# A change to a kernel

A Trainium2 kernel in raw Bass. Each change is traced through the code before it is run; then its result is given, and at the end why.

## The inputs

From the reference program:

~~~python
D_MODEL = 2048
BATCH = 1
SEQ = 256
DEPTH = 1
EPS = 1e-6
N_BRANCH = 3
BRANCH_WIDTH = D_MODEL // 4
SGU_GROUPS = 8
SGU_GROUP_DIM = BRANCH_WIDTH // SGU_GROUPS
SGU_CHUNK = 128
MOBA_HEADS = 8
MOBA_HEAD_DIM = BRANCH_WIDTH // MOBA_HEADS
MOBA_BLOCK = 256
MOBA_TOPK = 3
MOBA_QBLOCK = 64
POOL_WINDOWS = (2, 4, 8, 16)
POOL_GROUPS = 4
POOL_GROUP_DIM = BRANCH_WIDTH // POOL_GROUPS
IN_SPLIT_POINTS = tuple(BRANCH_WIDTH * i for i in range(1, 7))
IN_WIDTH = 6 * BRANCH_WIDTH + N_BRANCH * D_MODEL
D_FF = 11 * D_MODEL // 4
CONV_WIDTH = 3
N_MOD = 6
_first_inputs = first_inputs
_narrow_inputs = first_inputs
N_META = 16
MLA_HEADS = 16
Q_LORA = 512
KV_LORA = 512
QK_NOPE = 128
QK_ROPE = 64
V_HEAD = 128
ROPE_THETA = 10000.0
Q_BLOCK = 128
SSM_WIDTH = 1024
SSM_GROUP = 16
SSM_GROUPS = SSM_WIDTH // SSM_GROUP
SSM_STATE = 64
DT_MIN = 1e-3
DT_MAX = 1e-1
N_BRANCH_2 = 2
D_FF_2 = -(-8 * D_MODEL // (3 * 256)) * 256
OFF_Q = Q_LORA
OFF_KV = OFF_Q + KV_LORA
def setup_inputs(seed=0):
    out = dict(first_inputs(seed))
    for name, value in second_inputs(seed + 1).items():
        if name != "x":
            out[name + "_2"] = value
    return out
def setup_inputs(seed=0):
    import zlib
    import numpy as np
    out = dict(_drawn_inputs(seed))
    spreads = {}
    factors = {'meta_tokens_2': 8.0,
     'norm_mix_2': 8.0,
     'w_in_2': 4.114,
     'norm_q_2': 8.0,
     'w_q_up_2': 8.0,
     'norm_kv_2': 8.0,
     'w_kv_up_2': 7.282,
     'w_attn_proj_2': 7.275,
     'ssm_lambda_re_2': 64.0,
     'ssm_lambda_im_2': 64.0,
     'ssm_log_step_2': 64.0,
     'ssm_b_re_2': 64.0,
     'ssm_b_im_2': 64.0,
     'ssm_c_re_2': 64.0,
     'ssm_c_im_2': 64.0,
     'ssm_d_2': 5.05,
     'w_glu_val_2': 4.436,
     'w_glu_gate_2': 8.0,
     'w_out_2': 3.797,
     'norm_ffn_2': 64.0,
     'norm_final_2': 7.662}
    for name, (base, spread) in spreads.items():
        noise = np.random.default_rng([zlib.crc32(name.encode()), seed]).standard_normal(out[name].shape)
        drawn = base * np.exp(spread * noise) if base else spread * noise
        out[name] = __import__('jax').numpy.asarray(drawn.astype(out[name].dtype))
    for name, factor in factors.items():
        out[name] = (out[name] * factor).astype(out[name].dtype)
    return out
~~~

## The kernel

This version passes the check below. Parts that the changes do not touch are left out, as marked.

~~~python
from contextlib import ExitStack, contextmanager
import numpy as np
import concourse.bass as bass
from concourse import mybir
F32 = mybir.dt.float32
F32R = mybir.dt.float32r
ALU = mybir.AluOpType
ACT = mybir.ActivationFunctionType
AX = mybir.AxisListType
P = 128
D = 2048
KD = D // P
S = 256
TT = S // P
# ... lines 15 to 17 left out
C = 512
GK = 4
BW = 512
NMOD = 6
FF = 5632
KF = FF // P
FC = FF // 256
# ... lines 25 to 44 left out
CH_DOWN2 = CH_DOWN1 + 4 + 4 + 8 + 4 + 8 + 4 + FC
CH_OUT2 = CH_DOWN2 - FC - 4
# ... lines 47 to 55 stand in the diff
DOWN_TILES = [4] * 8 + [3] * 4
G_IN1, G_MERGE, G_OUT1, G_UP, G_DOWN = 72, 12, 16, 88, 48
G_IN2, G_HEADS, G_PROJ, G_GLU, G_OUT2 = 48, 16, 16, 16, 16
N_GROUPS = G_IN1 + G_MERGE + G_OUT1 + G_UP + G_DOWN + G_IN2 + G_HEADS + G_PROJ + G_GLU + G_OUT2 + G_UP + G_DOWN
# ... lines 60 to 65 stand in the diff
    @property
    def n(self):
        if self.i is None:
            return self.base + self.k
        return self.i * self.per + (self.base + self.k)
    @property
    def slot(self):
        return self.base + self.k
    def on_bank(self, b):
        if self.i is None:
            return (self.base + self.k + 1 - b) // 2
        return self.i * (self.per // 2) + (self.base + self.k + 1 - b) // 2
    def early(self, n):
        return self.i is None and self.base + self.k < n
    def add(self, n=1):
        self.k += n
@contextmanager
def engine_loop(eng, times, *tallies):
    with eng.Fori(0, times) as i:
        for t, per in tallies:
            t.base, t.k, t.i, t.per = t.base + t.k, 0, i, per
        yield i
        for t, per in tallies:
            assert t.k == per, [(a.k, b) for a, b in tallies]
    for t, per in tallies:
        t.base, t.k, t.i = t.base + per * times, 0, None
class Chain:
    def __init__(self, eng, sem):
        self.eng, self.sem, self.t = eng, sem, Tally()
# ... lines 95 to 98 left out
def block_program(nc, a, out):
    with ExitStack() as ctx:
# ... lines 101 to 107 left out
        def sem(name):
            if name not in sems:
                sems[name] = ctx.enter_context(nc.semaphore(name))
            return sems[name]
        raw = at("w_raw", [P, 4, GK, C], 0)
# ... lines 113 to 122 left out
        wconv = small("conv_taps", [P, FC, 4, 4])
        mcol = small("mod_cols", [P, (NMOD - 2) * D // P])
        ones = small("ones", [P, 1])
        cond = small("cond", [P, KD])
        ssq = small("sumsq", [P, 8])
        rstd = small("rstd", [P, 8])
# ... lines 129 to 138 left out
        def u(name, shape, kb, dt=F32):
            return at(name, shape, U + kb, dt)
        ada1 = [u(f"ada1_{j}", [P, GK, C], 104 + 8 * j) for j in range(2)]
# ... lines 142 to 146 left out
        modr3 = u("mod_rows3", [D // P, P], 75.5)
        X0 = 64 - U
        h1T = [u("h1T_hi", [P, KD, S], 0, F32R), u("h1T_lo", [P, KD, S], 16, F32R)]
# ... lines 150 to 158 stand in the diff
        yp = u("pool_y", [P, 4, S], 88)
        sgug = u("sgu_g", [P, BW], 92)
# ... lines 161 to 240 left out
        tp = [ctx.enter_context(nc.psum_tensor(f"tp{i}", [P, C], F32)) for i in range(2)]
        ms = [ctx.enter_context(nc.psum_tensor(f"ms{i}", [P, C], F32)) for i in range(2)]
        block = ctx.enter_context(nc.Block())
# ... lines 244 to 249 stand in the diff
        tp_full, tp_hi = sem("tp_full"), sem("tp_hi")
        tp_free = [sem("tp_free0"), sem("tp_free1")]
        vt = brow[:].rearrange("p a b -> p (a b)")[:, 0:8 * NCH].rearrange("p (r q c) -> p r q c", r=2, q=4)
        sqj = brow[:, 0]
        gcol, gmix = mcol[:, 0:KD], mcol[:, KD:2 * KD]
# ... lines 255 to 262 stand in the diff
        def bank(n):
            return acc[n % 2]
        @block.sync
        def _(sp):
            def load(slot, src):
# ... lines 268 to 293 stand in the diff
                    sp.dma_start(a["g1_dram"][n], gs1[n % 2][:]).then_inc(g1_saved[n % 2], 16)
            for s in range(G_MERGE):
                sp.wait_ge(pe_used, G_IN1 + s + 1)
# ... lines 297 to 303 left out
            for s in range(G_OUT1):
                g_ = G_IN1 + G_MERGE + s
                sp.wait_ge(pe_used, g_ + 1)
                load(s % 4, a["w_stream"][g_ + 4])
                if s + 2 < A_OUT:
                    sp.wait_ge(mod_used, A_IN + s + 1)
                    load_ada(ada2, s % 2, a["ada_stream"][N_FRONT + A_IN + s + 2])
            def stream(g0, g1):
                with sp.Fori(0, (g1 - g0) // 4) as i:
                    for j in range(4):
                        sp.wait_ge(pe_used, i * 4 + (g0 + j + 1))
                        load(j, row(a["w_stream"], i * 4 + (g0 + j + 4)))
            def one(g_):
                sp.wait_ge(pe_used, g_ + 1)
# ... lines 318 to 385 left out
        def _(pool):
# ... lines 387 to 389 left out
            def fetch(name, dst, src):
                pool.dma_start(dst, src).then_inc(sem("ld_" + name), 16)
            def bc(row):
                return row.partition_broadcast(P)
            def rsqrt_mean(width, parts):
                pool.wait_ge(sem("ssq"), norms.n + 1)
# ... lines 396 to 400 left out
                pool.sem_inc(sem("rstd"), 1)
            chain(g.memset(mhalf[:], -0.5))
# ... lines 403 to 411 stand in the diff
            fetch("small", ssmd[:], a["ssm_d"])
            fetch("tril", tril[:], a["tril"])
            rsqrt_mean(D, [(P, 0, 2)])
            def bias_row(n):
# ... lines 416 to 422 stand in the diff
            fetch("pool_c", poolm[:], a["pool_m"])
# ... lines 424 to 435 left out
            def save_mod(count, src, n0, n1):
                pool.wait_ge(sem("mod_rows"), count)
                pool.dma_start(a["mod_dram"][n0:n1].rearrange("a (b p) -> (a b) p", p=P), src).then_inc(sem("mod_saved"), 16)
            def gate_back(i):
# ... lines 440 to 444 left out
                else:
# ... lines 446 to 452 stand in the diff
            pool.wait_ge(sem("y3_lo"), 4)
            fetch("x", x[:], a["x"].rearrange("(t p) d -> p t d", p=P))
            def rsqrt_chunks(so_far):
# ... lines 456 to 464 left out
                pool.sem_inc(sem("rstd"), 1)
# ... lines 466 to 469 left out
            def roots(so_far, sums, n):
# ... lines 471 to 473 left out
                def root(o, src):
                    chain(g.tensor_scalar(o, src, 1.0 / D, EPS, ALU.mult, ALU.add))
                    chain(g.tensor_tensor(o, o, mhalf[:, 0:2], ALU.pow))
                    pool.sem_inc(sem("rstd"), 1)
# ... lines 478 to 483 left out
                pool.wait_ge(sem("sums"), 4 * n - 2)
                add(r2, sums[:, :, 0], sums[:, :, 1])
                for c in (2, 3):
                    pool.wait_ge(sem("sums"), 4 * n - 3 + c)
# ... lines 488 to 491 left out
            pool.wait_ge(sem("mod_rows"), 1)
# ... lines 493 to 501 left out
            pool.wait_ge(sem("ssq"), norms.n + 1)
# ... lines 503 to 509 left out
            pool.sem_inc(sem("rstd"), 1)
# ... lines 511 to 657 left out
            for n in range(8):
                if n >= 2:
                    pool.wait_ge(sem("g_used"), n - 1)
                if n == 4:
                    pool.wait_ge(pe_used, G_BEFORE_HEADS + G_HEADS + G_PROJ)
# ... lines 663 to 665 left out
            pool.wait_ge(pe_used, N_GROUPS - G_DOWN)
# ... lines 667 to 669 left out
        def _(act):
            chain = Chain(act, sem("act_chain"))
            m, rounds, his = Tally(), Tally(), Tally()
            sc = nc.scalar
# ... lines 674 to 680 stand in the diff
                act.wait_ge(tp_full, rounds.n + 1)
                sc.activation(dst, tp[rounds.slot % 2][:, 0:w], ACT.Copy).then_inc(tp_hi, 1)
                rounds.add()
            def turns_hi(dst, n):
                for k in range(n // 2):
                    turn_hi(dst[:, 2 * k:2 * k + 2, :].rearrange("p a b -> p (a b)"))
            def squares(src, junk, where, cs, more=False):
                for k, c in enumerate(cs):
                    ins = sc.activation(junk(k), src(k), ACT.Square, accum_out=ssq[:where, c:c + 1])
                    if k < len(cs) - 1 or more:
                        chain(ins)
                return ins
# ... lines 693 to 702 stand in the diff
                    if m.n >= 4 * BRANCH + 6 and m.n % 4 == 2 and m.n < 4 * (BRANCH + 12) + 6:
                        gate((m.n - 6) // 4 - BRANCH)
            def gate(n):
                act.wait_ge(acc_free, BRANCH + n + 1)
# ... lines 707 to 712 left out
            def copy_round(r, dst, w):
                act.wait_ge(tp_full, r + 1)
                sc.activation(dst, tp[r % 2][:, 0:w], ACT.Copy).then_inc(tp_free[r % 2], 1)
            def hi_round(r, dst):
                act.wait_ge(tp_full, r + 1)
                sc.activation(dst, tp[r % 2][:], ACT.Copy).then_inc(tp_hi, 1)
            def pool_out(r):
                act.wait_ge(sem("pool_y"), r + 1)
                for q in range(2):
                    k = 2 * r + q
# ... lines 723 to 745 stand in the diff
                act.wait_ge(sem("max"), units.n + 1)
                s, f = units.slot % 2, units.slot % 4
                sc.activation(sct[:, s, 0:w], sct[:, s, 0:w], ACT.Exp, bias=nmax[:, f:f + 1],
                              accum_out=rsum[:, f:f + 1]).then_inc(sem("exp"), 1)
                units.add()
            def qk_copy(hp):
                r = R1[f"qk{hp}"]
                act.wait_ge(tp_full, r + 1)
                q = qkT[:, hp % 2].rearrange("p a b -> p (a b)")
                sc.activation(q[:, 0:S], tp[r % 2][:, 0:S], ACT.Copy, scale=SCALE1)
                sc.activation(q[:, S:2 * S], tp[r % 2][:, S:2 * S], ACT.Copy).then_inc(tp_free[r % 2], 1)
            for hp in range(4):
                b = 4 * BRANCH + 10 * hp
                to(b + 2)
                qk_copy(hp)
# ... lines 761 to 778 stand in the diff
                to(G_IN1 + 3 * n + 6)
# ... lines 780 to 789 left out
            def bank_squares(n, ready):
                act.wait_ge(pe_used, ready)
# ... lines 792 to 794 left out
            def x_squares(sums, n, new):
# ... lines 796 to 798 left out
                act.sem_inc(sem("sums"), 1)
            def normed(y, n, new, root):
                act.wait_ge(sem("x_new"), new)
                act.wait_ge(sem("rstd"), root)
# ... lines 803 to 805 left out
            def hi_mod(n):
                for k in range(2 * n, 2 * n + 2):
                    act.wait_ge(tp_full, rounds.n + 1)
                    for q in range(2):
                        kk = 2 * k + q
                        ins = sc.activation(h2T[0][:, kk], tp[rounds.slot % 2][:, q * S:(q + 1) * S], ACT.Identity,
                                            scale=scol2[:, 0, kk:kk + 1], bias=mcol[:, KD + kk:KD + kk + 1])
                    ins.then_inc(tp_hi, 1)
                    rounds.add()
            def hi_gain(dst, col, n, off=0):
                for k in range(2 * n, 2 * n + 2):
                    act.wait_ge(tp_full, rounds.n + 1)
                    for q in range(2):
                        kk = 2 * k + q
                        ins = sc.activation(dst[:, kk, off:off + S], tp[rounds.slot % 2][:, q * S:(q + 1) * S], ACT.Copy,
                                            scale=col[:, kk:kk + 1])
# ... lines 822 to 832 left out
            act.wait_ge(sem("mod_cols"), 3)
# ... lines 834 to 845 left out
            def up1(c, last=False):
# ... lines 847 to 849 left out
                for f in range(4):
                    ins = sc.activation(zc[:, f], bank(upc.slot)[:].rearrange("p a (b s) -> p (a b) s", s=S)[:, f],
                                        ACT.Identity, scale=wconv[:, bass.ds(c, 1), f, 2:3].rearrange("p a b -> p (a b)"),
                                        bias=wconv[:, bass.ds(c, 1), f, 3:4].rearrange("p a b -> p (a b)"))
# ... lines 854 to 888 left out
                        act.sem_inc(sem("ssq"), 1)
# ... lines 890 to 913 left out
            squares(lambda k: qlat[:, k], lambda k: latsq[:], P, (0, 1)).then_inc(sem("ssq"), 1)
            act.wait_ge(sem("lat"), 2)
            act.wait_ge(sem("ssq"), SSQ_LAT)
            squares(lambda k: kvlat[:, k], lambda k: latsq[:], P, (3, 4), True)
            squares(lambda k: kvlat[:META, 2], lambda k: latsq[:META, :], META, (5,)).then_inc(sem("ssq"), 1)
# ... lines 919 to 1069 left out
            act.wait_ge(sem("rstd"), NORMS_X3 + 1)
            sc.activation(fin[:, 1], fin[:, 1], ACT.Copy, scale=rstd[:, 1:2]).then_inc(sem("fin1"), 1)
        @block.vector
        def _(dve):
            chain = Chain(dve, sem("dve_chain"))
            m, chunks, rounds, los, norms = Tally(), Tally(), Tally(), Tally(), Tally()
            v = nc.vector
            def split():
                s = m.slot
                dve.wait_ge(hi_made, m.n + 1)
                v.tensor_tensor(wlo[:, s % 4], raw[:, s % 4], whi[:, s % 4].bitcast(F32), ALU.subtract).then_inc(lo_made, 1)
                m.add()
            def finish(n=4):
                for _ in range(n):
                    split()
                dve.wait_ge(pe_used, m.n - 2)
# ... lines 1086 to 1088 left out
            def turn_lo(lo, hi, w=2 * S):
                dve.wait_ge(tp_hi, los.n + 1)
                v.tensor_tensor(lo, tp[rounds.slot % 2][:, 0:w], hi.bitcast(F32), ALU.subtract).then_inc(tp_free[rounds.slot % 2], 1)
                los.add()
                rounds.add()
            def turns_lo(dst, n):
                for k in range(n // 2):
                    lo, hi = (d[:, 2 * k:2 * k + 2, :].rearrange("p a b -> p (a b)") for d in (dst[1], dst[0]))
                    turn_lo(lo, hi)
            def turn_copy(parts):
                dve.wait_ge(tp_full, rounds.n + 1)
# ... lines 1100 to 1102 left out
                ins.then_inc(tp_free[rounds.slot % 2], 1)
                rounds.add()
            def turned():
                for b in range(2):
                    dve.wait_ge(tp_free[b], rounds.on_bank(b))
            def rstd_wait():
                dve.wait_ge(sem("rstd"), norms.n + 1)
# ... lines 1110 to 1134 stand in the diff
                dve.wait_ge(ada_in[b], (adas.on_bank(b) + 1) * 16)
                for q in range(GK):
                    k = g * GK + q
# ... lines 1138 to 1141 left out
                dve.sem_inc(mod_used, 1)
                if g == GK - 1:
                    dve.sem_inc(mod_acc, 1)
# ... lines 1145 to 1151 stand in the diff
                o = pg[:, c] if n < 0 else gs1[n % 2][:]
# ... lines 1153 to 1163 stand in the diff
                dve.wait_ge(tp_full, r + 1)
                chain(v.tensor_tensor(mcol[:, 4 * j:4 * j + 4], mcol[:, 4 * j:4 * j + 4], tp[r % 2][:, 0:4], ALU.add))
                dve.sem_inc(tp_free[r % 2], 1)
            def lo_round(r, lo, hi):
                dve.wait_ge(tp_hi, los.n + 1)
                v.tensor_tensor(lo, tp[r % 2][:], hi.bitcast(F32), ALU.subtract).then_inc(tp_free[r % 2], 1)
                los.add()
            def mod_bias(c0, c1, total):
                dve.wait_ge(mod_sum, total)
                v.tensor_tensor(mcol[:, c0:c1], mcol[:, c0:c1], ms[0][:, 0:c1 - c0], ALU.add).then_inc(sem("mod_cols"), 1)
            def pooled(r):
                dve.wait_ge(sem("pooled"), r + 1)
                v.tensor_copy(pooledT[:, 2 * r:2 * r + 2].rearrange("p a b -> p (a b)"), ms[0][:]).then_inc(sem("pooledT"), 1)
            def pool_lo(r):
# ... lines 1178 to 1184 stand in the diff
            dve.wait_ge(sem("p_act"), 1)
            for t in range(TT):
                chain(v.reduce_sum(ssq[:, 6 + t:7 + t], pg[:, V_, t], AX.X))
# ... lines 1188 to 1201 stand in the diff
                o = pg[:, V_, t].rearrange("p (g d) -> p g d", g=8)
                chain(v.tensor_tensor(o, ms[t][:].rearrange("p (g d) -> p g d", g=8),
# ... lines 1204 to 1220 stand in the diff
                s, f = units.slot % 2, units.slot % 4
                chain(v.scalar_tensor_tensor(sct[:, s, 0:w], a_, scale, b_, ALU.mult, ALU.add))
# ... lines 1223 to 1225 left out
            def pair_lo(hp):
                dve.wait_ge(sem("y3_hi"), hp + 1)
                v.tensor_tensor(y3T[1][:, 1, hp], ms[1][:, 0:S], y3T[0][:, 1, hp].bitcast(F32), ALU.subtract).then_inc(sem("y3_lo"), 1)
            slopes = [2.0 ** (-(8.0 / HEADS1) * (h + 1)) for h in range(HEADS1)]
            dve.wait_ge(sem("ld_dist"), 16)
            for hp in range(4):
                b = 4 * BRANCH + 10 * hp
                for n in range(4):
# ... lines 1234 to 1241 stand in the diff
                        pair_lo(hp - 1)
                    to(b + 5 + 2 * n)
                    f = u_ % 4
# ... lines 1245 to 1255 stand in the diff
                f = outs.slot % 4
                dve.wait_ge(sem("exp"), 16 + outs.n + 1)
# ... lines 1258 to 1264 left out
            for i in range(G_MERGE):
# ... lines 1266 to 1269 left out
                dve.wait_ge(pe_used, G_IN1 + i + 1)
# ... lines 1271 to 1296 left out
            def lo_mod(n):
                for k in range(2 * n, 2 * n + 2):
                    dve.wait_ge(tp_hi, los.n + 1)
                    for q in range(2):
                        kk = 2 * k + q
# ... lines 1302 to 1308 left out
            def lo_gain(lo, hi, col, n, off=0):
                for k in range(2 * n, 2 * n + 2):
                    dve.wait_ge(tp_hi, los.n + 1)
                    for q in range(2):
                        kk = 2 * k + q
# ... lines 1314 to 1334 left out
                        dve.wait_ge(sem("mod_cols"), 2)
                        dve.wait_ge(sem("ld_cols"), 16)
                        v.scalar_tensor_tensor(scol2[:, 0], mcol[:, 2 * KD:3 * KD], 1.0, scol2[:, 1], ALU.add, ALU.mult).then_inc(sem("mod_cols"), 1)
# ... lines 1338 to 1393 left out
            dve.sem_inc(sem("mod_rows"), 1)
# ... lines 1395 to 1405 left out
                        dve.wait_ge(sem("rstd"), R_META)
# ... lines 1407 to 1489 left out
            lr, li, stp, mag, phi, kk, sn, cs, t9, t10 = (scol[:, j] for j in (0, 1, 3, 4, 5, 6, 7, 8, 9, 10))
# ... lines 1491 to 1588 left out
            def scale(j, n):
# ... lines 1590 to 1721 left out
        def _(pe):
            m, chunks, rounds = Tally(), Tally(), Tally()
            mm, tr = nc.tensor.matmul, nc.tensor.transpose
# ... lines 1725 to 1773 left out
            def turn(blocks):
                if not rounds.early(2):
                    pe.wait_ge(tp_free[rounds.slot % 2], rounds.on_bank(rounds.slot % 2))
                t = tp[rounds.slot % 2]
                for src, c in blocks:
                    n = src.shape[0]
                    w = int(np.prod(src.shape[1:]))
                    ins = tr(t[0:w, c:c + n], src, ident[0:n, 0:n])
                ins.then_inc(tp_full, 1)
                rounds.add()
            def turns(src, n):
                for k in range(n // 2):
                    turn([(src[:, t, (2 * k + q) * P:(2 * k + q + 1) * P], q * S + t * P) for q in range(2) for t in range(TT)])
            def turned():
# ... lines 1788 to 1815 stand in the diff
                    for q in range(GK):
                        k = g * GK + q
# ... lines 1818 to 1823 stand in the diff
                    if g == 0:
                        begin_chunk()
                    rows_group(bank(chunks.slot - 1), h1T, g)
            def copied(r):
                pe.wait_ge(tp_free[r % 2], r // 2 + 1)
            def ring(name):
                r = rounds.n
                assert R1[name] == r, (name, r)
                pe.wait_ge(tp_free[r % 2], rounds.on_bank(r % 2))
                return tp[r % 2]
            def product(j):
                t = ring(f"mod{j}")
                pe.wait_ge(mod_acc, sums.n + 1)
                for f in range(4):
                    ins = mm(t[:, f:f + 1], macc1[j % 2][:, f * P:(f + 1) * P], ones[:], start=True, stop=True)
                ins.then_inc(tp_full, 1)
                rounds.add()
                sums.add()
            def mod_product(macc, col):
                pe.wait_ge(mod_acc, sums.n + 1)
# ... lines 1844 to 1855 left out
            def pool_y(r):
# ... lines 1857 to 1859 left out
                for q in range(2):
# ... lines 1861 to 1874 stand in the diff
            for t in range(TT):
# ... lines 1876 to 1900 stand in the diff
                turn([(pg[:, Q_ + w_, t, hp * P:(hp + 1) * P], (2 * w_ + t) * P) for w_ in range(2) for t in range(TT)])
            def scores1(hp, n):
                h, qt = divmod(n, 2)
# ... lines 1904 to 1930 left out
            for hp in range(4):
# ... lines 1932 to 1935 left out
                qk_turn(hp)
# ... lines 1937 to 1967 stand in the diff
                pe.wait_ge(sem("merged"), n + 1)
                for k in range(2 * n, 2 * n + 2):
                    turn([(merged[:, t, (2 * k + q) * P:(2 * k + q + 1) * P], q * S + t * P) for q in range(2) for t in range(TT)])
# ... lines 1971 to 2020 left out
            pe.wait_ge(sem("mod_cols"), 4)
# ... lines 2022 to 2264 left out
                    pe.wait_ge(sem("rstd"), NORMS_X3)
# ... lines 2266 to 2274 left out
def kernel(**inputs):
# ... lines 2276 to 2321 left out
    w_ada = np.concatenate([g["w_ada"][:, D:2 * D], g["w_ada"][:, :D], g["w_ada"][:, 2 * D:]], 1)
    b_ada = g["b_ada"].reshape(-1)
    feed = {"w_stream": np.stack(stream), "ada_stream": np.stack(groups(w_ada))}
# ... lines 2325 to 2334 stand in the diff
    feed["norm_ffn"], feed["norm_final"] = g["norm_ffn_2"].reshape(KD, P).T, f["norm_final_2"]
    feed["meta"] = f["meta_tokens_2"]
    taps = np.concatenate([g["w_conv"], g["b_conv"][None]], 0).reshape(4, 2, FC, 2, P)
# ... lines 2338 to 2372 left out
    feed["rope_cols"] = np.stack([np.tile(np.cos(angT), (4, 1)),
                                  np.tile(np.concatenate([-np.sin(angT), np.sin(angT)]), (2, 1))], 1).astype(one)
    feed["eyek"] = np.concatenate([np.tile(np.eye(32, dtype=one), (4, 1)), np.zeros((P, P - 32), one)], 1)
    nc = bacc.Bacc("TRN2", target_bir_lowering=False, num_devices=1)
    feed = {k: np.ascontiguousarray(v) for k, v in feed.items()}
# ... lines 2378 to 2389 left out
~~~

## The check

Each version is built for the chip and then run in the instruction-level simulator with its race detector on. The run must end, and the outputs must be finite and agree with the reference within bounds. A version can fail by a data race, a semaphore race, a deadlock, NaN or inf, wrong values, a read of memory that it has not written, or a refusal by the build. The simulator fills memory that was never written with NaN and refuses most reads of bytes that still belong to an earlier tile.

## Change 1, to the kernel above

~~~diff
--- before.py
+++ after.py
@@ -47,9 +47,11 @@
 R_OUT1, R_META, R_DOWN1, NORMS_X3 = 3, 5, 6, 10
 BRANCH = 6
 V_, U_, Z_, Q_, K_, VA_ = range(BRANCH)
-ROUNDS1 = ["mod0", "ws0", "ws1", "mod1", "sgu0", "sgu1", "mod2", "qk0", "p0", "p1", "mod3", "p2", "p3", "qk1",
-           "p4", "mod4", "p5", "p6", "p7", "qk2", "mod5", "p8", "p9", "p10", "p11", "qk3", "mod6",
-           "p12", "p13", "p14", "mod7", "p15", "mod_rows1", "mod8"]
+ROUNDS1 = ["ws0", "ws1", "mod0", "sgu0", "sgu1", "mod1", "qk0", "mod2", "p0", "p1", "p2", "p3", "qk1", "mod3",
+           "p4", "p5", "p6", "mod4", "p7", "qk2", "mod_rows1", "p8", "p9", "mod5", "p10", "p11", "qk3",
+           "p12", "mod6", "p13", "p14", "p15", "mod7", "mod8"]
+N_EARLY = 8
+SIDE = [8, 9] + list(range(10, 67, 2)) + [67, 68, 70, 71, 72]
 R1 = {n: 8 + i for i, n in enumerate(ROUNDS1)}
 R_MERGE = 8 + len(ROUNDS1)
 CH_GATES2 = 18 + 12 + 4 + FC + 4 + 4
@@ -60,6 +62,7 @@
 G_BEFORE_HEADS = G_IN1 + G_MERGE + G_OUT1 + G_UP + G_DOWN + G_IN2
 N_FRONT = 2 * D // C * (KD // GK)
 A_IN, A_OUT, A_UP = 36, 12, 16
+assert len(SIDE) == A_IN
 class Tally:
     def __init__(self):
         self.base, self.k, self.i, self.per = 0, 0, None, 0
@@ -150,9 +153,10 @@
         pg = u("proj", [P, BRANCH, TT, C], 32)
         gs1 = [u(f"gates_out{j}", [P, TT, C], 56 + 4 * j) for j in range(2)]
         gb1 = [u(f"gates_in{j}", [P, TT, C], 32 + 4 * j) for j in range(3)]
-        h1 = u("h1", [P, TT, D], 56)
+        adaf = [u(f"ada_first{j}", [P, GK, C], 40 + 8 * j) for j in range(4)]
+        xT = u("xT", [P, KD, S], 72)
+        xm = u("x_mod", [P, GK, S], 96)
         tril = u("tril", [P, P], 88)
-        row1, rowT1 = u("row1", [P, 2, D], 32), u("rowT1", [P, D], 48)
         y3T = [u("y3T_hi", [P, 3, 4, S], 64, F32R), u("y3T_lo", [P, 3, 4, S], 76, F32R)]
         wsn = u("sgu_w", [P, 8, P], 56)
         wsT = u("sgu_wT", [P, 8, P], 60)
@@ -244,6 +248,7 @@
         raw_in = [sem(f"raw_in{i}") for i in range(4)]
         ada_used, hi_made, lo_made, pe_used = sem("ada_used"), sem("hi_made"), sem("lo_made"), sem("pe_used")
         ada_in = [sem("ada_in0"), sem("ada_in1")]
+        first_in = [sem(f"first_in{i}") for i in range(4)]
         mod_used, mod_acc, mod_sum = sem("mod_used"), sem("mod_acc"), sem("mod_sum")
         acc_free = sem("acc_free")
         g1_saved = [sem("g1_saved0"), sem("g1_saved1")]
@@ -255,8 +260,10 @@
         wflat = wconv[:].rearrange("p a b c -> p (a b c)")
         metaT = wflat[:, 0:KD * META].rearrange("p (k s) -> p k s", s=META)
         sums2 = wflat[:, 256:264].rearrange("p (t c) -> p t c", c=4)
+        bcol, pcol = wflat[:, 0:2 * KD].rearrange("p (i k) -> p i k", k=KD), wflat[:, 2 * KD:3 * KD]
+        acol, scol1 = wflat[:, 3 * KD:4 * KD], wflat[:, 4 * KD:5 * KD]
         rrow = wconv[:].rearrange("p a b c -> p (a b c)")[:, 0:S]
-        modr1 = wconv[0:2 * D // P].rearrange("p a b c -> p (a b c)")[:, 0:P]
+        modr1 = wconv[0:D // P].rearrange("p a b c -> p (a b c)")[:, 0:P]
         zc = brow[:].rearrange("p a b -> p (a b)").rearrange("p (f s) -> p f s", f=4)
         def cols(t, n, w=C):
             return t[:, :, n * w:(n + 1) * w]
@@ -268,26 +275,33 @@
                 sp.dma_start(raw[:, slot].rearrange("p k c -> p (k c)"), src).then_inc(raw_in[slot], 16)
             def row(t, g):
                 return t[bass.ds(g, 1)].rearrange("g p n -> (g p) n")
-            for j in range(4):
-                load(j, a["ada_stream"][j])
-            with sp.Fori(1, N_FRONT // 4) as i:
-                for j in range(4):
-                    sp.wait_ge(ada_used, (i - 1) * 4 + j + 1)
-                    load(j, row(a["ada_stream"], i * 4 + j))
-            for j in range(4):
-                sp.wait_ge(ada_used, N_FRONT - 3 + j)
-                load(j, a["w_stream"][j])
+            def first(p):
+                c, r = divmod(p, 2 * GK)
+                h, g = divmod(r, GK)
+                if p >= 4:
+                    sp.wait_ge(ada_used, p - 3)
+                sp.dma_start(adaf[p % 4][:].rearrange("p k c -> p (k c)"),
+                             a["ada_stream"][(h * 4 + c) * GK + g]).then_inc(first_in[p % 4], 16)
+            def early(s):
+                if s >= 4:
+                    sp.wait_ge(pe_used, s - 3)
+                load(s % 4, a["w_stream"][s % 2 * 4 + s // 2])
+            for p in range(N_FRONT):
+                first(p)
+                if p >= 7 and p % 4 == 3:
+                    early(p // 4 - 1)
+            early(N_EARLY - 1)
             def load_ada(dst, slot, src):
                 sp.dma_start(dst[slot][:].rearrange("p k c -> p (k c)"), src).then_inc(ada_in[slot], 16)
-            for j in range(2):
-                load_ada(ada1, j, a["ada_stream"][N_FRONT + j])
-            for s in range(G_IN1):
+            for s in range(4, G_IN1):
                 sp.wait_ge(pe_used, s + 1)
                 load(s % 4, a["w_stream"][s + 4])
-                r = s // 2 - 1
-                if s % 2 == 0 and s and r + 2 < A_IN:
-                    sp.wait_ge(mod_used, r + 1)
-                    load_ada(ada1, r % 2, a["ada_stream"][N_FRONT + r + 2])
+                if s in (5, 6):
+                    load_ada(ada1, s - 5, a["ada_stream"][N_FRONT + s - 5])
+                for r in range(A_IN - 2):
+                    if SIDE[r] == s:
+                        sp.wait_ge(mod_used, r + 1)
+                        load_ada(ada1, r % 2, a["ada_stream"][N_FRONT + r + 2])
                 n = s // 4 - BRANCH - 1
                 if s % 4 == 3 and n >= 0:
                     sp.wait_ge(sem("g1_act"), n + 1)
@@ -403,9 +417,9 @@
             g.memset(ones[:], 1.0).then_inc(sem("ones"), 1)
             fetch("cond", cond[:], a["c"])
             fetch("x", x[:], a["x"].rearrange("(t p) d -> p t d", p=P))
-            fetch("rows1", row1[:].rearrange("p a b -> p (a b)"), bc(a["b_ada"][0]))
-            fetch("rows1", rowT1[:], bc(a["g_pre_mix"]))
             fetch("ident", ident[:], a["ident"])
+            fetch("first_cols", bcol, a["b_ada_first"])
+            fetch("first_cols", pcol, a["g_pre_mix"])
             fetch("mcol", mcol[:], a["b_ada_cols"])
             fetch("small", sgub[:], a["sgu_b"])
             fetch("small", pscale[:], a["pool_scale"])
@@ -416,7 +430,7 @@
                 fetch(f"brow{n % 2}", brow[:, n % 2], bc(a["b_in"][0, n * C:(n + 1) * C]))
             bias_row(0)
             bias_row(1)
-            pool.wait_ge(sem("h1"), 8)
+            pool.wait_ge(ada_used, N_FRONT)
             pool.wait_ge(tp_full, 8)
             fetch("sguw", wsn[:], a["sgu_w"])
             fetch("sgug", sgug[:], bc(a["sgu_g"]))
@@ -446,7 +460,7 @@
                     pool.wait_ge(sem("pooledT"), 2)
                     pool.wait_ge(tp_full, R1["sgu1"] + 1)
                 fetch(f"g1_{br}", gb1[br][:], a["g1_dram"][4 * br + n])
-            save_mod(1, modr1, 0, 2)
+            save_mod(1, modr1, 0, 1)
             for i in range(12):
                 gate_back(i)
             pool.wait_ge(sem("mod_saved"), 16)
@@ -674,7 +688,7 @@
             def split():
                 s = m.slot
                 up = 0 if m.i is None else m.i * (m.per // 4)
-                act.wait_ge(raw_in[s % 4], (up + (N_FRONT + s) // 4 + 1) * 16)
+                act.wait_ge(raw_in[s % 4], (up + s // 4 + 1) * 16)
                 sc.activation(whi[:, s % 4], raw[:, s % 4], ACT.Copy).then_inc(hi_made, 1)
                 m.add()
             def turn_hi(dst, w=2 * S):
@@ -693,10 +707,18 @@
             act.wait_ge(sem("ld_cond"), 16)
             sc.activation(cond[:], cond[:], ACT.Silu).then_inc(sem("cond"), 1)
             act.wait_ge(sem("ld_x"), 16)
-            squares(lambda k: x[:, k], lambda k: h1[:, k], P, (0, 1)).then_inc(sem("ssq"), 1)
-            split()
-            split()
-            turns_hi(h1T[0], KD)
+            xflat = xT[:].rearrange("p k s -> p (k s)")
+            squares(lambda k: x[:, k], lambda k: xflat[:, k * D:(k + 1) * D], P, (0, 1)).then_inc(sem("ssq"), 1)
+            for r in range(KD // 2):
+                act.wait_ge(tp_full, r + 1)
+                sc.activation(xflat[:, r * C:(r + 1) * C], tp[r % 2][:], ACT.Copy).then_inc(tp_free[r % 2], 1)
+            for c in range(4):
+                act.wait_ge(sem("mod_evac"), c + 1)
+                for k in range(GK * c, GK * c + GK):
+                    ins = sc.activation(h1T[0][:, k], xT[:, k], ACT.Identity, scale=acol[:, k:k + 1], bias=scol1[:, k:k + 1])
+                ins.then_inc(sem("h1_hi"), 1)
+                split()
+                split()
             def to(s):
                 while m.n <= s:
                     split()
@@ -723,23 +745,23 @@
                     ins = sc.activation(yp[:, k], ms[1][:, q * S:(q + 1) * S], ACT.Copy, scale=pscale[:, k:k + 1])
                 chain(ins)
                 sc.activation(y3T[0][:, 2, 2 * r:2 * r + 2], yp[:, 2 * r:2 * r + 2], ACT.Copy).then_inc(sem("yp_hi"), 1)
-            to(5)
+            to(9)
             gelu(V_)
-            to(9)
+            to(10)
             gelu(U_)
-            to(10)
+            to(12)
             act.wait_ge(sem("v_cent"), 1)
             squares(lambda k: pg[:, V_, k], lambda k: sc1[:].rearrange("p a b -> p (a b)"), P, (0, 1)).then_inc(sem("ssq"), 1)
-            to(11)
+            to(13)
             for r in range(2):
                 copy_round(R1[f"ws{r}"], wsT[:, 4 * r:4 * r + 4].rearrange("p a b -> p (a b)"), C)
-            to(18)
+            to(20)
             for r in range(2):
                 hi_round(R1[f"sgu{r}"], y3T[0][:, 0, 2 * r:2 * r + 2].rearrange("p a b -> p (a b)"))
             act.wait_ge(sem("ld_small"), 48)
-            to(21)
+            to(23)
             pool_out(0)
-            to(24)
+            to(26)
             pool_out(1)
             units = Tally()
             def exps(sct, w):
@@ -761,18 +783,18 @@
                 for n in range(4):
                     w = (n % 2 + 1) * P
                     to(b + 5 + 2 * n)
+                    if (hp, n) == (2, 0):
+                        r = R1["mod_rows1"]
+                        act.wait_ge(tp_full, r + 1)
+                        chain(sc.activation(modr1[0:D // P], tp[r % 2][0:D // P, 0:P], ACT.Copy))
+                        act.sem_inc(tp_free[r % 2], 1)
+                        act.sem_inc(sem("mod_rows"), 1)
                     exps(sc1, w)
                     to(b + 6 + 2 * n)
                     copy_round(R1[f"p{4 * hp + n}"], pT1[:, n % 2, 0:w], w)
                 to(b + 13)
                 act.wait_ge(sem("pv1"), 4 * (hp + 1))
                 sc.activation(y3T[0][:, 1, hp], ms[1][:, 0:S], ACT.Copy).then_inc(sem("y3_hi"), 1)
-            to(70)
-            r = R1["mod_rows1"]
-            act.wait_ge(tp_full, r + 1)
-            chain(sc.activation(modr1[0:2 * D // P], tp[r % 2][0:2 * D // P, 0:P], ACT.Copy))
-            act.sem_inc(tp_free[r % 2], 1)
-            act.sem_inc(sem("mod_rows"), 1)
             to(73)
             rounds.add(R_MERGE - rounds.n)
             for n in range(4):
@@ -1110,25 +1132,29 @@
                 norms.add()
             def scaled(dst, src, c, row, np_=P):
                 return v.scalar_tensor_tensor(dst, src, rstd[:np_, c:c + 1], row, ALU.mult, ALU.mult)
-            dve.wait_ge(sem("ld_rows1"), 32)
-            for n in range(2 * D // C):
-                c = slice(n % 4 * C, (n % 4 + 1) * C)
-                r = row1[:, n // 4, c]
-                dve.wait_ge(ada_used, (n + 1) * 4)
-                chain(v.tensor_tensor(r, ms[n % 2][:], r, ALU.add))
+            rstd_wait()
+            for t in range(TT):
+                v.tensor_scalar(x[:, t], x[:, t], rstd[:, t:t + 1], None, ALU.mult).then_inc(sem("xn"), 1)
+            dve.wait_ge(sem("ld_first_cols"), 32)
+            for c in range(4):
+                dve.wait_ge(ada_used, 2 * GK * (c + 1))
+                k = slice(GK * c, GK * c + GK)
+                v.tensor_tensor(scol1[:, k], ms[c % 2][:, GK:2 * GK], bcol[:, 1, k], ALU.add)
+                chain(v.tensor_tensor(acol[:, k], ms[c % 2][:, 0:GK], bcol[:, 0, k], ALU.add))
+                chain(v.scalar_tensor_tensor(acol[:, k], acol[:, k], 1.0, pcol[:, k], ALU.add, ALU.mult))
                 dve.sem_inc(sem("mod_evac"), 1)
-                if n < 4:
-                    chain(v.scalar_tensor_tensor(r, r, 1.0, rowT1[:, c], ALU.add, ALU.mult))
-                    if n == 0:
-                        rstd_wait()
-                for t in range(TT):
-                    if n < 4:
-                        chain(scaled(h1[:, t, c], x[:, t, c], t, r))
-                    else:
-                        v.tensor_tensor(h1[:, t, c], h1[:, t, c], r, ALU.add).then_inc(sem("h1"), 1)
-            split()
-            split()
-            turns_lo(h1T, KD)
+                if c == 0:
+                    for b in range(2):
+                        dve.wait_ge(tp_free[b], KD // 4)
+                for i in range(GK):
+                    kk = GK * c + i
+                    ins = v.tensor_scalar(xm[:, i], xT[:, kk], acol[:, kk:kk + 1], scol1[:, kk:kk + 1], ALU.mult, ALU.add)
+                chain(ins)
+                dve.wait_ge(sem("h1_hi"), c + 1)
+                v.tensor_tensor(h1T[1][:, k], xm[:], h1T[0][:, k].bitcast(F32), ALU.subtract).then_inc(sem("h1"), 1)
+                split()
+                split()
+            dve.wait_ge(sem("h1"), 4)
             adas = Tally()
             def ada_group(slots, macc, g):
                 b = adas.slot % 2
@@ -1145,7 +1171,7 @@
                 adas.add()
             def evac(c):
                 n = c - BRANCH
-                dve.wait_ge(pe_used, 4 * c + 4)
+                dve.wait_ge(pe_used, 4 * c + 4 if c else N_EARLY - 1)
                 dve.wait_ge(sem(f"ld_brow{c % 2}"), (c // 2 + 1) * 16)
                 if n >= 2:
                     dve.wait_ge(g1_saved[n % 2], 16 * (n // 2))
@@ -1153,11 +1179,13 @@
                 v.tensor_tensor(o, bank(c)[:], brow[:, c % 2:c % 2 + 1, :].to_broadcast([P, TT, C]), ALU.add).then_inc(acc_free, 1)
             def to(s):
                 while m.n <= s:
-                    r = m.n // 2 - 1
-                    if m.n % 2 == 0 and r < A_IN:
+                    if m.n in SIDE:
+                        r = SIDE.index(m.n)
                         ada_group(ada1, macc1[r // 4 % 2], r % 4)
                     split()
-                    if m.n % 4 == 2 and m.n < 4 * (BRANCH + 12) + 6:
+                    if m.n == N_EARLY + 1:
+                        evac(0)
+                    elif m.n % 4 == 2 and m.n < 4 * (BRANCH + 12) + 6:
                         evac((m.n - 6) // 4)
             def mod_cols(j):
                 r = R1[f"mod{j}"]
@@ -1178,7 +1206,7 @@
                 dve.wait_ge(sem("yp_hi"), r + 1)
                 k = slice(2 * r, 2 * r + 2)
                 v.tensor_tensor(y3T[1][:, 2, k], yp[:, k], y3T[0][:, 2, k].bitcast(F32), ALU.subtract).then_inc(sem("yp_lo"), 1)
-            to(8)
+            to(10)
             dve.wait_ge(sem("ld_mcol"), 16)
             dve.wait_ge(sem("ld_small"), 48)
             dve.wait_ge(sem("ld_sgug"), 16)
@@ -1188,14 +1216,13 @@
                 chain(v.tensor_scalar(ssq[:, 6 + t:7 + t], ssq[:, 6 + t:7 + t], 1.0 / BW, None, ALU.mult))
                 chain(v.tensor_scalar(pg[:, V_, t], pg[:, V_, t], ssq[:, 6 + t:7 + t], None, ALU.subtract))
             dve.sem_inc(sem("v_cent"), 1)
-            to(10)
-            mod_cols(0)
-            to(12)
+            to(14)
             rstd_wait()
             for t in range(TT):
                 chain(scaled(pg[:, V_, t], pg[:, V_, t], t, sgug[:]))
             dve.sem_inc(sem("v_norm"), 1)
-            to(14)
+            mod_cols(0)
+            to(16)
             dve.wait_ge(sem("p_act"), 2)
             for t in range(TT):
                 dve.wait_ge(sem("sgu_mix"), t + 1)
@@ -1204,17 +1231,17 @@
                                       sgub[:].unsqueeze(2).to_broadcast([P, 8, 64]), ALU.add))
                 chain(v.tensor_tensor(pg[:, U_, t], pg[:, V_, t], pg[:, U_, t], ALU.mult))
             dve.sem_inc(sem("y_sgu"), 1)
-            to(18)
-            mod_cols(1)
+            to(20)
             for r in range(2):
                 lo_round(R1[f"sgu{r}"], *(d[:, 0, 2 * r:2 * r + 2].rearrange("p a b -> p (a b)") for d in (y3T[1], y3T[0])))
-            to(19)
+            to(21)
             pooled(0)
             to(22)
+            mod_cols(1)
+            to(24)
             pool_lo(0)
             pooled(1)
-            to(26)
-            mod_cols(2)
+            to(27)
             pool_lo(1)
             units = Tally()
             def softmax_in(sct, w, a_, scale, b_):
@@ -1234,8 +1261,11 @@
                     h, qt = divmod(n, 2)
                     u_, w = 4 * hp + n, (qt + 1) * P
                     to(b + 4 + 2 * n)
-                    if n == 3 - hp:
-                        mod_cols(3 + hp)
+                    j = {(0, 1): 2, (1, 0): 3, (1, 3): 4, (2, 3): 5, (3, 2): 6}.get((hp, n))
+                    if j:
+                        mod_cols(j)
+                    if j == 3:
+                        dve.sem_inc(sem("mod_cols"), 1)
                     dve.wait_ge(sem("sc_full"), u_ + 1)
                     softmax_in(sc1, w, dist[:, qt, 0:w], slopes[2 * hp + h], ms[0][:, 0:w])
                     if hp and n == 0:
@@ -1245,11 +1275,10 @@
                     dve.wait_ge(sem("exp"), u_ + 1)
                     chain(v.reciprocal(rinv[:, f:f + 1], rsum[:, f:f + 1]))
                     v.tensor_scalar(sc1[:, u_ % 2, 0:w], sc1[:, u_ % 2, 0:w], rinv[:, f:f + 1], None, ALU.mult).then_inc(sem("p_scaled"), 1)
-            to(66)
-            mod_cols(7)
-            dve.sem_inc(sem("mod_cols"), 1)
             to(68)
             pair_lo(3)
+            to(69)
+            mod_cols(7)
             rounds.add(R_MERGE - rounds.n)
             outs = Tally()
             def unit_out(dst, src):
@@ -1788,28 +1817,18 @@
                 for b in range(2):
                     pe.wait_ge(tp_free[b], rounds.on_bank(b))
             pe.wait_ge(sem("cond"), 1)
-            modc = Tally()
-            def mods():
-                for n in range(2):
-                    if not modc.early(2):
-                        pe.wait_ge(sem("mod_evac"), modc.n - 1)
-                    for g in range(4):
-                        pe.wait_ge(raw_in[g], (modc.n + 1) * 16)
-                        for q in range(GK):
-                            k = g * GK + q
-                            ins = mm(ms[n][:], cond[:, k:k + 1].to_broadcast([P, P]), raw[:, g, q], start=k == 0, stop=k == KD - 1)
-                        ins.then_inc(ada_used, 1)
-                    modc.add()
-            mods()
-            with engine_loop(pe, N_FRONT // 8 - 1, (modc, 2)) as i:
-                mods()
-            pe.wait_ge(sem("ld_ident"), 16)
-            for n in range(4):
-                pe.wait_ge(sem("h1"), 2 * n + 2)
-                for k in range(2 * n, 2 * n + 2):
-                    turn([(h1[:, t, (2 * k + q) * P:(2 * k + q + 1) * P], q * S + t * P) for q in range(2) for t in range(TT)])
-            turned()
-            sums = Tally()
+            def first_mods(c, h):
+                if c >= 2 and h == 0:
+                    pe.wait_ge(sem("mod_evac"), c - 1)
+                for g in range(GK):
+                    p = (2 * c + h) * GK + g
+                    pe.wait_ge(first_in[p % 4], (p // 4 + 1) * 16)
+                    for q in range(GK):
+                        k = g * GK + q
+                        for f in range(4):
+                            ins = mm(ms[c % 2][:, h * GK + f:h * GK + f + 1], adaf[p % 4][:, q, f * P:(f + 1) * P], cond[:, k:k + 1],
+                                     start=k == 0 and f == 0, stop=k == KD - 1, skip_group_check=True)
+                    ins.then_inc(ada_used, 1)
             def rows_group(b, xT, g):
                 s = begin_group()
                 for t in range(TT):
@@ -1818,6 +1837,21 @@
                         ins = three(b[:, t], xT[0][:, k, t * P:(t + 1) * P], xT[1][:, k, t * P:(t + 1) * P],
                                     whi[:, s, q], wlo[:, s, q], k == 0, k == KD - 1)
                 end_group(ins)
+            first_mods(0, 0)
+            first_mods(0, 1)
+            pe.wait_ge(sem("ld_ident"), 16)
+            pe.wait_ge(sem("xn"), TT)
+            for k in range(KD // 2):
+                turn([(x[:, t, (2 * k + q) * P:(2 * k + q + 1) * P], q * S + t * P) for q in range(2) for t in range(TT)])
+            chunks.add(2)
+            for c in range(4):
+                for n in range(2):
+                    if c < 3:
+                        first_mods(c + 1, n)
+                    if n == 0:
+                        pe.wait_ge(sem("h1"), c + 1)
+                    rows_group(bank(n), h1T, c)
+            sums = Tally()
             def to(s):
                 while m.n <= s:
                     g = m.n % 4
@@ -1861,14 +1895,14 @@
                     ins = mm(ms[1][:, q * S:(q + 1) * S], poolw[:, 2 * r + q], pooledT[:, 2 * r + q], start=True, stop=True)
                 ins.then_inc(sem("pool_y"), 1)
             pe.wait_ge(sem("ones"), 1)
-            to(7)
-            product(0)
-            to(9)
+            to(10)
             pe.wait_ge(sem("sguw_m"), 1)
             for r in range(2):
                 ring(f"ws{r}")
                 turn([(wsn[:, 4 * r + q], q * P) for q in range(4)])
-            to(12)
+            to(11)
+            product(0)
+            to(14)
             copied(R1["ws0"])
             copied(R1["ws1"])
             pe.wait_ge(sem("v_norm"), 1)
@@ -1876,25 +1910,22 @@
                 for g in range(8):
                     ins = mm(ms[t][:, g * 64:(g + 1) * 64], wsT[:, g], pg[:, V_, t, g * 64:(g + 1) * 64], start=True, stop=True)
                 ins.then_inc(sem("sgu_mix"), 1)
-            to(15)
-            product(1)
-            to(16)
+            to(18)
             pe.wait_ge(sem("y_sgu"), 1)
             for k in range(2):
                 ring(f"sgu{k}")
                 turn([(pg[:, U_, t, (2 * k + q) * P:(2 * k + q + 1) * P], q * S + t * P) for q in range(2) for t in range(TT)])
-            to(17)
+            to(19)
+            product(1)
             pe.wait_ge(sem("ld_pool_c"), 32)
             pe.wait_ge(acc_free, Z_ + 1)
             pooled(0)
-            to(19)
+            to(21)
             pool_y(0)
-            to(20)
+            to(22)
             pooled(1)
-            to(22)
+            to(23)
             pool_y(1)
-            to(23)
-            product(2)
             def qk_turn(hp):
                 pe.wait_ge(acc_free, K_ + 1)
                 ring(f"qk{hp}")
@@ -1937,31 +1968,31 @@
                 to(b + 1)
                 if hp:
                     pv1(hp - 1, 3)
-                if hp == 3:
-                    product(6)
+                if hp == 1:
+                    product(3)
                 to(b + 2)
                 scores1(hp, 0)
                 to(b + 3)
+                if hp == 0:
+                    product(2)
                 if hp == 2:
-                    product(5)
+                    pe.wait_ge(sem("mod_cols"), 1)
+                    ring("mod_rows1")
+                    turn([(mcol[:, 0:D // P], 0)])
                 for n in range(3):
                     to(b + 4 + 2 * n)
                     p1_turn(hp, n)
                     scores1(hp, n + 1)
                     to(b + 5 + 2 * n)
                     pv1(hp, n)
-                    if n + hp == 1:
+                    if (hp, n) in ((1, 2), (2, 1), (3, 0)):
                         product(3 + hp)
-            to(63)
-            product(7)
             to(64)
             p1_turn(3, 3)
             to(65)
             pv1(3, 3)
-            to(68)
-            pe.wait_ge(sem("mod_cols"), 1)
-            ring("mod_rows1")
-            turn([(mcol[:, 0:2 * D // P], 0)])
+            to(66)
+            product(7)
             to(71)
             product(8)
             def merged_turns(n):
@@ -2325,10 +2356,11 @@
     feed["x"] = f["x"][0]
     feed["c"] = f["c"][0].reshape(KD, P).T
     feed["b_in"] = branch(g["b_in"]).reshape(1, -1)
-    feed["b_ada"] = np.concatenate([b_ada[D:2 * D], b_ada[:D]])[None]
+    feed["b_ada_first"] = np.stack([b_ada[D:2 * D].reshape(KD, P).T, b_ada[:D].reshape(KD, P).T], 1)
     feed["b_ada_cols"] = b_ada[2 * D:].reshape(-1, P).T
-    for name in ("g_pre_mix", "g_post_mix", "g_post_ffn"):
+    for name in ("g_post_mix", "g_post_ffn"):
         feed[name] = g[name]
+    feed["g_pre_mix"] = g["g_pre_mix"].reshape(KD, P).T
     feed["g_pre_ffn"] = g["g_pre_ffn"].reshape(KD, P).T
     feed["sgu_g"] = g["sgu_norm_g"]
     feed["norm_mix"], feed["norm_q"], feed["norm_kv"] = g["norm_mix_2"].reshape(KD, P).T, g["norm_q_2"], g["norm_kv_2"]
~~~

### Trace

**Step 1. Hunks, in order.**
- `ROUNDS1` is reordered, with `N_EARLY = 8` and `SIDE` added. This moves the tp rounds and ada_group positions.
- `h1`, `row1` and `rowT1` go. `adaf` (U+40..72 KB), `xT` (72..88) and `xm` (96..100) arrive.
- `first_in` is four semaphores. `bcol`, `pcol`, `acol` and `scol1` sit in `wflat` 0..80, and `modr1` shrinks to 16 rows.
- SP: `first(p)`, `early(s)`, later ada1 loads.
- Pool: `first_cols` fetches, a wait on `ada_used` instead of `h1`, and `save_mod` of one row.
- ACT: xT evacuation, `h1T[0]` by Identity, new `to()` positions, mod_rows1 copied at (2,0).
- DVE: x scaled in place, acol/scol1, xm, `h1T[1]`, evac(0) at m = 9, mod_cols moved.
- PE: column-shaped `first_mods`, transposes of x, interleaved chunks 0 and 1, products moved.
- Host: `b_ada_first`, and `g_pre_mix` as columns.

**Step 2. Does `start=k == 0 and f == 0` lose a column?** Each `first_mods(c, h)` writes ms[c%2] columns 4h..4h+3. At k=0, f=0 clears the bits of the whole bank. Columns f=1..3 then find clear bits and overwrite, and k=1..15 add. The Trainium skill's PSUM page says `first_mm` clears bits, not data. The h=1 start therefore clears bits over finished h=0 columns and leaves their sums. M is 128, so all quadrants are covered. Values stand.

**Step 3. Are weights and columns matched?** Stream index `(h*4+c)*GK+g` takes h=0 from w_ada's first D columns, which are `D:2D` (scale), and h=1 from `:D`. Output column f holds feature 512c+128f+p, column 4c+f of the `reshape(KD, P).T` layout. `bcol` index 0 is scale and index 1 is shift; acol adds index 0 and scol1 adds index 1. Shapes are [P,4] throughout, with one PSUM input per DVE instruction.

**Step 4. ms reuse.** PE waits `mod_evac >= c-1` at c=2 (value 1) and c=3 (value 2). DVE increments after two chained instructions, whose waits cover both ms reads. Its own read waits `ada_used >= 8(c+1)`, that is 8, 16, 24, 32. No bank is shared while in use.

**Step 5. SP against PE in the front.** N_FRONT is 32. SP issues early(0) at p=7, early(1) at 11, (2) at 15, (3) at 19, (4) at 23 with pe_used>=1, (5) at 27 with >=2, (6) at 31 with >=3, then (7) with >=4. PE does p 0..7, transposes, p 8..11, group 0, p 12..15, group 1, and so on. Before p 24..27 it has finished groups 0..3, so early(4) and early(5) pass. For c=3, h1>=4 needs ada_used 32, reached before group 6. `s%2*4+s//2` gives 0,4,1,5,2,6,3,7, matching bank(0)/bank(1) alternation. Raw slot s is refilled after pe_used s-3, which follows both splits of s-4. No cycle.

**Step 6. ACT reading its own xT.** Could the Identity read xT before its copy lands? Rounds 0..5 are proved complete by tp_full waits of later rounds, since PE waits tp_free first. Rounds 6 and 7 feed k=12..15, read after mod_evac>=4. DVE reached that after `wait_ge(tp_free[b], KD // 4)` = 4 per bank, all eight copies. The junk squares in xflat end before `ssq`, hence before xn and the transposes.

**Step 7. DVE side.** acol is chained, and scol1 precedes it in order. xm's last write is chained before the subtract. The next c's chains finish that subtract before xm is rewritten. ACT's h1T[0] is covered by `h1_hi`. Both SBUF inputs start at partition 0. `dve.wait_ge(sem("h1"), 4)` closes xm before DVE later writes anywhere over it.

**Step 8. Overlays.** pg c=0,1 occupy 32..40, below adaf. c=2 (40..44) is written by evac(2) after pe_used 12, past all first_mods. wsn at 56..60 lies under adaf[2], and Pool waits ada_used 32. y3T over adaf/xT is written after the sgu rounds. tril begins at 88, where xT ends. modr1 over bcol/acol is written at (2,0), long after. Addresses of poolm, dist, macc1 and x stand on omitted lines; no overlap can be shown.

**Step 9. Interleaved chunks and evac.** `chunks.add(2)` makes chunk 2 the next begin_chunk. Bank 0's last group is m=6, so evac(0) at pe_used 7 is exact, and evac(1) waits 8. DVE runs evac(0) at m=9 and evac(1) at m=10, releasing chunks 2 and 3. ACT waits raw_in `s//4+1`: s=0 gives 16, s=4 gives 32, correct now that ada data no longer uses raw.

**Step 10. SIDE.** It has 2+29+5 = 36 entries. Loads of r=0,1 occur at s=5,6, and load r+2 follows mod_used r+1 at s=SIDE[r]. pe_used s+1 already implies DVE passed that ada_group. Last load: r=35 at s=70, used at m=72. macc1 reuse: j=2 starts at m=22 after mod_cols(0) at 14; j=3 at 30 after mod_cols(1) at 22; j=5 at 46 after mod_cols(3) at 38; j=8 at 68 after mod_cols(6) at 62. All precede the overwrite.

**Step 11. Ring order and tight waits.** mod0 is round 10 and needs tp_free[0]>=5, which is ACT's ws0 copy after to(13). Raw 13 needs pe_used 10, while PE stands past group 11; it passes. mod_acc 1 comes at DVE m=12, inside to(14), which needs only pe_used 12. sgu1 (12) needs bank 0 at 6: mod_cols(0) supplies it. mod1 (13) needs bank 1 at 6 (lo_round), and mod_acc 2 at m=20 in to(20). mod2 waits for m=28, which DVE's to(28) reaches. mod3 waits for m=36, before DVE's evac at 38 (pe_used 36, already reached). mod4, 5 and 6 wait for m=44, 52, 60, each the next `to` of DVE. mod7 waits for 67, in to(68).

The called order hp by hp gives qk1, mod3, p4..p6, mod4, p7, qk2, mod_rows1, p8, p9, mod5, as listed. p3, p7 and p11 are turned on omitted lines. mod_rows1 (28) is freed by ACT before p9 (30).

**Step 12. Counters dropped with the old front.** turns_hi and turns_lo left together, so tp_hi and los both start at 0. ACT and DVE repair rounds with `R_MERGE - rounds.n`, and PE's eight turns add 8. `mod_cols` rises once after j=3, when mcol 0..15 is complete. The transpose reads only those 16 columns, and modr1 holds 16 rows. Whether anything reads mod_dram row 1 stands on omitted lines; the shift's visible reader uses `mcol[:, KD+kk]` directly.

**Step 13. Weighing.** No fault follows from the printed lines. The riskiest new access is ACT's read of xT with the ms-derived acol/scol1, closed by `act.wait_ge(sem("mod_evac"), c + 1)` and DVE's tp_free wait. What remains is hidden addresses above U+88 that Pool may fetch over xm, and row 1 of mod_dram. The forecast is a pass.

Verdict before the run: it passes the check (chance of passing: 82 in 100).

### Result

The version passed the check.

## Why change 1 passed

A near version deadlocked:

~~~text
DeadlockException: Deadlock detected!
simulate(): machine quiescent with 15 timeline(s) still parked — deadlock:
  Core 0: PE waits for ACT, ACT waits for PE.
  The program has branches, so an instruction said to be still to come may never run.
  Core 0: PE is stuck at I-9309 (EventSemaphore, just before kernel.py:1810): tp_free1 (Sem123) is 12 and must be >= 13. ACT I-2133
~~~

From that version to this one:

~~~diff
--- before.py
+++ after.py
@@ -1262,5 +1262,5 @@
                     u_, w = 4 * hp + n, (qt + 1) * P
                     to(b + 4 + 2 * n)
-                    j = {(0, 1): 2, (1, 0): 3, (2, 0): 4, (2, 3): 5, (3, 3): 6}.get((hp, n))
+                    j = {(0, 1): 2, (1, 0): 3, (1, 3): 4, (2, 3): 5, (3, 2): 6}.get((hp, n))
                     if j:
                         mod_cols(j)
~~~

The fragile place is the two-bank tp ring. `qk2` is round 27 on bank 1. By `on_bank`, it needs tp_free1 at 13, so rounds 1, 3, ... 25 must be freed. Round 25 is `mod4`, and only DVE's `mod_cols(4)` frees it.

The passing entry `(1, 3): 4` runs after `to(44)`. That needs hi_made at 45, which ACT's `to(44)`, ahead of its copy of p6, already supplies, so the free does not depend on `qk2`.

The near version used `(2, 0): 4`, which runs after `to(48)` and needs hi_made at 49. ACT has made 48 splits after `to(b + 13)` = `to(47)` at the end of hp = 1. It then waits for `pv1` at 8, and PE calls `pv1(1, 3)` only after `qk_turn(2)`, the very turn that it withholds.

The message says "tp_free1 (Sem123) is 12 and must be >= 13" and "PE waits for ACT, ACT waits for PE". No named round other than 27 asks bank 1 for 13. The printed part of the message does not name the waits of ACT and DVE: by the code, likely ACT's `act.wait_ge(sem("pv1"), 4 * (hp + 1))` for hp = 1 and DVE's `split`.

The rule comes from the kernel's own round counting. The other moved entry, `mod6` from (3, 3) to (3, 2), is not needed to explain this stop. Its own effect was not run.

On a chip. No chip run of this version is shown, and a pass in the simulator leaves that open.

The trace in hindsight. The forecast was right. Step 11 came nearest. It checked the call order, and that the sums for mod4, mod5 and mod6 (m = 44, 52, 60) are reached, which recount correctly. It never tested when those rounds are freed. The bank 1 count that `qk2` needs, 13 with `mod4` at round 25, is absent, so the deadlock that lay one table entry away was not closed. Step 8 (addresses), step 11 (the turns of p3, p7 and p11) and step 12 (readers of mod_dram row 1) rest partly on left-out lines. The result settles the doubts of step 13 about Pool fetches over `xm` and about mod_dram row 1, as far as this check reaches.

To carry over. When rounds of a shared two-bank ring are reordered, compute for each round the free count it needs. Then check that the engine freeing the round two places earlier can reach that line without work that another engine issues only after the new round.
